# A change to a kernel

A Trainium2 kernel in raw Bass. Each change is traced through the code before it is run; then its result is given, and at the end why.

## The inputs

From the reference program:

~~~python
D_MODEL = 1024
BATCH = 1
SEQ = 256
DEPTH = 2
PLE_DIM = 256
GRID_W = 64
NA_HEADS = 8
NA_HEAD_DIM = 64
NA_ROWS = 8
NA_COLS = 16
NA_BAND = 2 * NA_COLS
NA_NCB = GRID_W // NA_COLS
NA_WIDTH = NA_HEADS * NA_HEAD_DIM
MLA_HEADS = 8
MLA_NOPE = 64
MLA_ROPE = 32
MLA_V = 64
MLA_Q_LORA = 768
MLA_KV_LORA = 256
MLA_WIDTH = MLA_HEADS * MLA_V
ROPE_THETA = 10000.0
Q_BLOCK = 128
N_IN = 3 * NA_WIDTH + MLA_Q_LORA + MLA_KV_LORA + MLA_ROPE + 2 * D_MODEL
D_FF = 2816
N_EXPERTS = 8
TOP_K = 2
D_FF_EXPERT = 3584
N_DENSE = (DEPTH + 1) // 2
N_MOE = DEPTH // 2
DEEPNORM_ALPHA = (2 * DEPTH) ** 0.25
DEEPNORM_BETA = (8 * DEPTH) ** -0.25
LN_EPS = 1e-5
RMS_EPS = 1e-6
MASK_VALUE = -1e30
DEPTH_2 = 1
HEAD_DIM = 64
N_HEADS_A = 4
N_HEADS_C = 4
N_HEADS_D = 4
CONV_CH = 4 * HEAD_DIM
CONV_K = 3
MIX_WIDTH = (N_HEADS_A + N_HEADS_C + N_HEADS_D) * HEAD_DIM + CONV_CH
N_GROUPS = MIX_WIDTH // HEAD_DIM
BLOCK = 128
CMP_LEN = 32
CMP_STRIDE = 16
CMP_HIDDEN = 256
SEL_BLOCK = 64
N_SELECT = 16
def setup_inputs(seed=0):
    out = dict(first_inputs(seed))
    for name, value in second_inputs(seed + 1).items():
        if name != "x":
            out[name + "_2"] = value
    return out
def setup_inputs(seed=0):
    import zlib
    import numpy as np
    out = dict(_drawn_inputs(seed))
    spreads = {}
    factors = {'b_gate': 8.0,
     'q_norm_g': 8.0,
     'w_uq': 2.714,
     'kv_norm_g': 8.0,
     'na_rpb': 8.0,
     'moe_b_router': 3.648,
     'b_gate_2': 8.0,
     'g_q_nsa_2': 8.0,
     'g_k_cmp_2': 8.0,
     'g_k_slc_2': 8.0,
     'g_k_win_2': 8.0,
     'pe_k_cmp_2': 7.783,
     'g_q_dil_2': 8.0,
     'g_k_dil_2': 8.0,
     'g_out_2': 3.729,
     'g_ffn_2': 4.663}
    for name, (base, spread) in spreads.items():
        noise = np.random.default_rng([zlib.crc32(name.encode()), seed]).standard_normal(out[name].shape)
        drawn = base * np.exp(spread * noise) if base else spread * noise
        out[name] = jnp.asarray(drawn.astype(out[name].dtype))
    for name, factor in factors.items():
        out[name] = (out[name] * factor).astype(out[name].dtype)
    return out
~~~

## The kernel

This version passes the check below. Parts that the changes do not touch are left out, as marked.

~~~python
from contextlib import ExitStack
import numpy as np
import concourse.bass as bass
from concourse import mybir
from concourse.alu_op_type import AluOpType as ALU
F32 = mybir.dt.float32
F32R = mybir.dt.float32r
I32 = mybir.dt.int32
U32 = mybir.dt.uint32
ACT = mybir.ActivationFunctionType
AX_X = mybir.AxisListType.X
P = 128
SEQ = 256
QT = SEQ // P
D = 1024
DT = D // P
# ... lines 17 to 61 left out
SLOTS, SLOT = 7, 4096
RING = SLOTS - 2
# ... lines 64 to 93 left out
SHORTS = 6
# ... lines 95 to 116 left out
    out, at = {}, 0
# ... lines 118 to 180 left out
def build(nc, t):
    with ExitStack() as ctx:
# ... lines 183 to 186 left out
        def parts(name, of, shape, first=0):
            return nc.alloc_sbuf_tensor_at(name, shape, F32R, offset=base_of[of] + 4 * first)
        def sem(name):
            return ctx.enter_context(nc.semaphore(name))
        ring = sb("weight_ring", [P, SLOTS, SLOT])
# ... lines 192 to 215 left out
        def tiles(ap, n):
            return ap.rearrange("p (t s) -> p t s", t=n)
# ... lines 218 to 221 left out
        ring_lo = [parts(f"weights_rest{i}", "weight_ring", [P, SLOT], SLOT * i) for i in range(SLOTS)]
        q_na, k_na, v_na, v_mla = [tiles(a, n) for a, n in zip(cut(arena_gate, [1024] * 4), (4, 4, QT, QT))]
# ... lines 224 to 227 left out
        alpha_ident = std[:, 0, 0:P]
        row_stats, row_mean, row_log, row_root = cut(tmp[:, 1, 0:32], [24, 4, 2, 2])
        merged_parts = [parts("merged_short", "arena_mla", [P, DT, SEQ]), parts("merged_rest", "arena_mla", [P, DT, SEQ], 2048)]
        gates = [work, z]
        q_nope, q_rope, k_nope, k_rope = cut(arena_mla, [NOPE_TILES * SEQ, ROPE_TILES * SEQ, NOPE_TILES * SEQ, SEQ])
        q_nope, q_rope, k_nope = tiles(q_nope, NOPE_TILES), tiles(q_rope, ROPE_TILES), tiles(k_nope, NOPE_TILES)
        o_na, o_mla = [tiles(a, 4) for a in cut(arena_o, [1024, 1024])]
# ... lines 235 to 241 stand in the diff
        ff_silu = arena_mla[:, 2048:3072].rearrange("p (b s) -> p b s", b=2)
        assert base_of["arena_o"] == base_of["work"] + 5 * 4 * DT * SEQ
        ff_x_both = parts("ffn_in_both", "work", [P, 6, DT * SEQ])[:, 0:6:5, :]
        ff_up = std[:, :, :].rearrange("p t s -> p (t s)")
        ff_x = [tiles(ff_x_both[:, i, :], DT) for i in range(2)]
        ff_h = [parts("ffn_hidden_short", "arena_mla", [P, 4, 2, SEQ]), parts("ffn_hidden_rest", "probs", [P, 4, 2, SEQ])]
        assert base_of["probsT"] == base_of["probs"] + 4 * QT * 2 * SEQ
        ff_w = [parts(f"ffn_weights_short{b}", "arena_gate", [P, 2048], 2048 * (1 - b)) for b in range(2)]
        x_tok = arena_bias[:, 0:2048].rearrange("p (t d) -> p t d", t=QT)
        GROUP_W = 4 * CAP
        x_hi = parts("tokens_short", "arena_mla", [P, DT, CAP])
        x_lo = parts("tokens_rest", "arena_mla", [P, DT, CAP], DT * CAP)
        h_hi = parts("hidden_short", "arena_gate", [P, 2, 4, CAP])
        h_lo = parts("hidden_rest", "arena_gate", [P, 2, 4, CAP], 2 * GROUP_W)
# ... lines 256 to 259 left out
        shorts = [parts(f"expert_short{i}", of, [P, 2048], first) for i, (of, first) in enumerate(
# ... lines 261 to 297 left out
        mix_x = [[parts(f"group{g}_short", "arena_mla", [P, 2, SEQ], at), parts(f"group{g}_rest", "arena_mla", [P, 2, SEQ], at + 512)]
# ... lines 299 to 326 left out
        act_tile_ready, act_tile_done = sem("act_tile_ready"), sem("act_tile_done")
        dve_tile_ready, dve_tile_done = sem("dve_tile_ready"), sem("dve_tile_done")
# ... lines 329 to 479 left out
        for at, (dmas, what) in enumerate(plan):
# ... lines 481 to 573 left out
        def _(sp):
# ... lines 575 to 583 left out
            def load_experts(turn):
# ... lines 585 to 591 left out
                def rest(e):
# ... lines 593 to 627 left out
        def _(pool):
            def load_bias(l):
                pool.dma_start(arena_bias[:, :], t["na_rpb"][l]).then_inc(bias_loaded, 16)
            def mask_bias(l):
                pool.wait_ge(bias_loaded, 16 * (l + 1))
                mask = const("na_mask").unsqueeze(1).to_broadcast([P, BIAS_ROWS, GRID_W])
                for h in range(NA_H):
                    nc.gpsimd.tensor_tensor(na_bias[:, h], na_bias[:, h], mask, ALU.add).then_inc(bias_masked, 1)
# ... lines 636 to 693 left out
            pool.wait_ge(dve_tile_done, keys_normed)
# ... lines 695 to 717 left out
        def _(pe):
# ... lines 719 to 725 left out
            def act_bank():
                i = n.a
                n.a += 1
                if i >= 2:
                    pe.wait_ge(act_tile_done, i - 1)
                return act_ps[i % 2]
            def dve_bank():
                i = n.d
                n.d += 1
                if i >= 2:
                    pe.wait_ge(dve_tile_done, i - 1)
                return dve_ps[i % 2]
# ... lines 738 to 745 left out
            def feature_tiles(what, w, rhs, tile=P, after=None):
                for j in range(w.shape[2] // tile):
                    out = act_bank() if what == "A" else dve_bank()
                    m = product(out[0:tile, 0:SEQ], cols(w, j * tile, (j + 1) * tile), rhs, after=after if j == 0 else None)
                    m.then_inc(act_tile_ready if what == "A" else dve_tile_ready, 1)
# ... lines 751 to 754 left out
            def norm_sum(matrix, src, after=None):
                product(act_bank()[:, 0:SEQ], [matrix] * len(src), src, after=after).then_inc(act_tile_ready, 1)
# ... lines 757 to 767 left out
            def attention(first, pairs, fill, turns=None):
                def scores(p):
# ... lines 770 to 774 left out
                    for i in range(QT):
                        tok = slice(i * P, (i + 1) * P)
                        for j, bank in zip(two, score_ps):
                            width = width_of(j, i)
                            m = nc.tensor.matmul(bank[:, i * SEQ:i * SEQ + width], j["q"][:, tok], j["k"][:, 0:width],
                                                 start=i == 0 or not j["rope"], stop=not j["rope"], skip_group_check=bool(j["rope"]))
                            if i == QT - 1 and not j["rope"]:
                                m.then_inc(scores_ready, 1)
                    for i in range(QT):
                        tok = slice(i * P, (i + 1) * P)
                        for j, bank in zip(two, score_ps):
                            if j["rope"]:
                                q, k = j["rope"]
                                m = nc.tensor.matmul(bank[:, i * SEQ:(i + 1) * SEQ], q[:, tok], k, start=False, stop=True,
                                                     skip_group_check=True)
                                if i == QT - 1:
                                    m.then_inc(scores_ready, 1)
                def turn(a):
# ... lines 793 to 798 left out
                    if turns is not None and a == 2 * first + 1:
                        pe.wait_ge(dve_tile_done, n.d)
# ... lines 801 to 809 left out
                def values(p):
# ... lines 811 to 815 left out
                    for i in range(tiles_k):
                        skip = i * P if two[0]["causal"] else 0
                        for b, j in enumerate(two):
                            m = nc.tensor.matmul(out_ps[j["at"], p % 2 * SEQ + skip:(p % 2 + 1) * SEQ], j["v"][i], probsT[0:ks, b, i, 0:SEQ - skip],
                                                 start=i == 0, stop=two[0]["causal"] or i == tiles_k - 1, skip_group_check=skip > 0)
# ... lines 821 to 839 left out
                    if p:
                        values(first + p - 1)
            def split_product(out, w, at, x_parts, first_k=0):
                short, rest = w
                steps = short.shape[1]
                for k in range(steps):
                    for i, (a, x_part) in enumerate(((short, 0), (short, 1), (rest, 0))):
# ... lines 847 to 852 stand in the diff
                    turned_residual(b, alpha_ident)
            def turned_residual(b, ident):
                for j in range(4):
                    nc.tensor.matmul(acc_ps[b][:, j * P:(j + 1) * P], x[:, b % 2 * 4 + j, b // 2 * P:(b // 2 + 1) * P],
                                     ident, start=j == 0, stop=False, skip_group_check=True)
            def merged_rows(l, after):
                for u in range(4):
                    block, c, _ = layer_units(l)[u]
                    pe.wait_ge(*layer_unit_split(l, u))
                    short, rest = tiles(ff_w[u % 2][:, :], 4), tiles(ring_lo[block % RING][:, c * 2048:(c + 1) * 2048], 4)
                    for i in range(QT):
                        for k in range(4):
                            if u < 2 and i == 0:
                                pe.wait_ge(*after(4 * c + k))
                            for p, (a, w) in enumerate(((0, short), (1, short), (0, rest))):
                                m = nc.tensor.matmul(acc_ps[2 * i + u // 2][:, :], merged_parts[a][:, 4 * c + k, i * P:(i + 1) * P], w[:, k, :],
                                                     start=False, stop=(c == 1 and k == 3 and p == 2), skip_group_check=True)
# ... lines 870 to 873 left out
            def ple_rows(l, after, beside=None, between=None):
                for i in range(4, 8):
# ... lines 876 to 879 left out
                    short, rest = tiles(ff_w[i % 2][:, :], 4), tiles(ring_lo[block % RING][:, c * 2048:(c + 1) * 2048], 4)
                    if c == 0:
                        banks = [act_bank(), act_bank()]
                    for r, bank in enumerate(banks):
                        for k in range(4):
                            if i < 6 and r == 0:
                                pe.wait_ge(*after(4 * c + k))
                            for p, (a, w) in enumerate(((0, short), (1, short), (0, rest))):
                                m = nc.tensor.matmul(bank[:, :], ff_x[a][:, 4 * c + k, r * P:(r + 1) * P], w[:, k, :],
                                                     start=(c == k == p == 0), stop=(c == 1 and k == 3 and p == 2))
                        if c:
                            m.then_inc(act_tile_ready, 1)
# ... lines 892 to 903 left out
            def half_terms(bank, w, at, k):
                short, rest = w
                both = ff_x_both[:, :, k * SEQ:(k + 1) * SEQ]
                if k:
                    nc.tensor.matmul(bank[:, 0:SEQ], rest[:, k, at], ff_x[0][:, k, :], start=False, stop=True, skip_group_check=True)
                m = nc.tensor.matmul(tiles(bank[:, :], 2), short[:, k, at], both, start=k == 0, stop=True,
                                     skip_group_check=k > 0)
                if k == 0:
                    nc.tensor.matmul(bank[:, 0:SEQ], rest[:, k, at], ff_x[0][:, k, :], start=False, stop=True, skip_group_check=True)
                return m
            def first_gate_tiles(w, after):
                for b in range(3):
                    turned_residual(b, const("ident"))
                banks = [act_bank(), act_bank()]
                for k in range(DT):
                    pe.wait_ge(*after(k))
                    for j, bank in enumerate(banks):
                        m = half_terms(bank, w, slice(j * P, (j + 1) * P), k)
                        if k == DT - 1:
                            m.then_inc(act_tile_ready, 1)
            def swiglu(f_tiles, after):
                units = ffn_units(f_tiles, n)
                for u, (kind, block, c, pair, _) in enumerate(units):
                    pe.wait_ge(ffn_w_split, n.unit + u + 1)
                    half = slice(c * 2048, (c + 1) * 2048)
                    short, rest = ff_w[u % 2][:, :], ring_lo[block % RING][:, half]
                    if kind == "w2":
                        pe.wait_ge(ffn_h_ready, n.pair + pair + 1)
                        short, rest = tiles(short, 2), tiles(rest, 2)
                        for b in range(4):
                            r, half = slice(b // 2 * P, (b // 2 + 1) * P), slice(b % 2 * 512, (b % 2 + 1) * 512)
                            for k in range(2):
                                for i, (w, h) in enumerate(((short, 0), (short, 1), (rest, 0))):
                                    m = nc.tensor.matmul(acc_ps[b][:, :], ff_h[h][:, pair % 4, k, r], w[:, k, half],
                                                         start=(pair == k == i == 0 and not after), stop=(2 * pair + k == f_tiles - 1 and i == 2),
                                                         skip_group_check=True)
# ... lines 940 to 943 left out
                    else:
                        short, rest = tiles(short, DT), tiles(rest, DT)
# ... lines 946 to 949 left out
                        for j in range(2):
# ... lines 951 to 954 left out
                            m.then_inc(act_tile_ready if kind == "w1" else dve_tile_ready, 1)
# ... lines 956 to 958 left out
            def experts(turn):
# ... lines 960 to 965 left out
                def up(it, kind, g, c):
# ... lines 967 to 976 left out
                    short, rest = tiles(shorts[u % SHORTS][:, :], 4), tiles(ring_lo[slot][:, half], 4)
# ... lines 978 to 988 left out
                def down(it, g, c):
# ... lines 990 to 996 left out
                    short, rest = tiles(shorts[u % SHORTS][:, :], 2), tiles(ring_lo[slot][:, half], 2)
# ... lines 998 to 1030 left out
                else:
                    pe.wait_ge(act_tile_done, n.a - 1)
                    pe.wait_ge(dve_tile_done, n.d)
# ... lines 1034 to 1049 left out
                for columns in range(2):
                    done = 0
                    for c in range(2):
# ... lines 1053 to 1056 left out
                        short, rest = tiles(shorts[u % SHORTS][:, :], 2), tiles(ring_lo[slot][:, half], 2)
                        for k in range(2):
                            for i, (h, w) in enumerate(((h_hi, short), (h_hi, rest), (h_lo, short))):
# ... lines 1060 to 1070 left out
            def first_latents(w, xs):
                banks = [dve_bank(), dve_bank()]
                def term(j, k):
                    m = nc.tensor.matmul(banks[j][:, 0:SEQ], w[:, k, j * P:(j + 1) * P], xs[k], start=k == 0, stop=k == DT - 1)
                    if k == DT - 1:
                        m.then_inc(dve_tile_ready, 1)
                for i, (k0, k1) in enumerate(zip(FIRST_CUTS, FIRST_CUTS[1:])):
# ... lines 1078 to 1094 left out
            for l in range(LAYERS):
                xs = k_tiles(x)
                for i, (c0, c1) in enumerate(lat_blocks(l)):
# ... lines 1098 to 1101 left out
                pe.wait_ge(in_x_split, 1 + DT * l)
                def in_weights(i):
                    block, c, _ = in_units(l)[i]
                    pe.wait_ge(in_w_split, (IN_UNITS + LAT_UNITS) * l + i + 1)
                    k = QLT if i in (6, 7, 8) else KVLT if i == 9 else DT
                    width = QLT * 256 if i in (6, 7, 8) else 2048
                    return tiles(in_w[i % 2][:, 0:width], k), tiles(ring_lo[block % RING][:, c * 2048:c * 2048 + width], k)
# ... lines 1109 to 1123 stand in the diff
                pe.wait_ge(latents_ready, 2 * l + 1)
                norm_sum(const("ones"), k_tiles(z, QLT))
                norm_sum(const("ones"), [z[:, QLT + i, :] for i in range(KVLT)])
                w = weights(DT, P)
                product(dve_bank()[:, 0:SEQ], cols(w, 0, P), xs).then_inc(dve_tile_ready, 1)
                banks = [act_bank() for _ in range(QT)]
                for c in range(2):
                    short, rest = in_weights(4 + c)
                    for i in range(QT):
                        for k in range(DT):
                            for p, (w, x_part) in enumerate(((short, 0), (short, 1), (rest, 0))):
                                m = nc.tensor.matmul(banks[i][:, c * 256:(c + 1) * 256], in_x[x_part][:, k, i * P:(i + 1) * P],
                                                     w[:, k, :], start=(k == p == 0), stop=(k == DT - 1 and p == 2))
                        if c:
                            m.then_inc(act_tile_ready, 1)
# ... lines 1139 to 1143 left out
                for i in (6, 7, 8):
                    w = in_weights(i)
                    for j in range(2):
                        split_product(act_bank()[:, 0:SEQ], w, slice(j * P, (j + 1) * P), lat_x).then_inc(act_tile_ready, 1)
                w = in_weights(9)
                n.block += 3
                for j in range(NOPE_TILES):
                    split_product(dve_bank()[:, 0:SEQ], w, slice(j * P, (j + 1) * P), lat_x, first_k=QLT).then_inc(dve_tile_ready, 1)
                pe.wait_ge(act_tile_done, queries_turned)
                nc.tensor.matmul(dve_bank()[:, :], const("turn"), q_rope, start=True, stop=True).then_inc(dve_tile_ready, 1)
                for i in range(QT):
                    bank = act_bank()
                    for k in range(KVLT):
                        for p, (a, part) in enumerate(((w[0], 0), (w[0], 1), (w[1], 0))):
                            m = nc.tensor.matmul(bank[:, :], lat_x[part][:, QLT + k, i * P:(i + 1) * P], a[:, k, D // 2:D],
                                                 start=(k == p == 0), stop=(k == KVLT - 1 and p == 2))
                    m.then_inc(act_tile_ready, 1)
                nc.tensor.matmul(dve_bank()[:, 0:SEQ], const("turn"), k_unturned, start=True, stop=True)\
                    .then_inc(dve_tile_ready, 1)
                heads_w = []
                def heads_tiles(o, j0, j1):
                    for j in range(j0, j1):
                        product(dve_bank()[:, 0:SEQ], cols(heads_w[-1], j * P, (j + 1) * P), k_tiles(o, 4)).then_inc(dve_tile_ready, 1)
                def beside_pair(p):
                    if p < layer_pairs:
                        w = in_weights(FIRST_GATE + p)
                        for j in range(2):
                            split_product(act_bank()[:, 0:SEQ], w, slice(j * P, (j + 1) * P), in_x).then_inc(act_tile_ready, 1)
# ... lines 1172 to 1184 left out
                for j in range(DT):
                    bank, at = dve_bank(), slice(j * P, (j + 1) * P)
                    for k in range(4):
                        if j == 0 and k % 2 == 0:
                            pe.wait_ge(heads_w_split, 2 * l + k // 2 + 1)
                        short = tiles(in_w[k // 2][:, :], 2)[:, k % 2, at]
                        for i, (w, o) in enumerate(((short, 0), (short, 1), (heads_rest[:, k, at], 0))):
                            m = nc.tensor.matmul(bank[:, 0:SEQ], w, o_x[o][:, k, :], start=(k == i == 0), stop=(k == 3 and i == 2))
                    m.then_inc(dve_tile_ready, 1)
# ... lines 1194 to 1198 left out
                def embedding(j0, j1):
                    for j in range(j0, j1):
                        half = slice(j // 2 * 512, (j // 2 + 1) * 512)
                        product(act_bank()[:, :], token_tiles(p_l, j % 2, 2), [w_ple[:, k, half] for k in range(2)])\
                            .then_inc(act_tile_ready, 1)
                embedding(0, 2)
                pe.wait_ge(dve_tile_done, n.d)
                turn_rows(2 * l, dve_ps + job_ps[0:2])
                embedding(2, 4)
                if l == 0:
# ... lines 1209 to 1211 left out
                    pe.wait_ge(dve_tile_done, n.d - 1)
# ... lines 1213 to 1215 left out
                else:
                    pe.wait_ge(x_ready, DT * (2 * l + 1))
                    def logits_by_expert():
                        product(dve_bank()[0:EXPERTS, 0:SEQ], [param("router_w")[:, 8 * k:8 * k + 8] for k in range(DT)], k_tiles(x))\
                            .then_inc(dve_tile_ready, 1)
                    def logits_turned():
                        pe.wait_ge(dve_tile_done, n.d)
# ... lines 1223 to 1226 left out
                        m.then_inc(dve_tile_ready, 1)
                        turn_x(lambda i: acc_ps[i], x_turned)
                    def places():
                        pe.wait_ge(sel_ready, 1)
                        bank = dve_bank()
                        nc.tensor.matmul(bank[:, 0:8], const("before"), sel[:, 0, 0:EXPERTS], start=True, stop=True)
                        product(bank[:, 8:16], [const("ones"), const("before")], [sel[:, i, 0:EXPERTS] for i in range(QT)])
                        product(bank[:, 16:24], [const("ones")] * QT, [sel[:, i, 0:EXPERTS] for i in range(QT)])\
                            .then_inc(dve_tile_ready, 1)
# ... lines 1236 to 1257 left out
            def two_tiles(bank, lhs, ready, after=None):
                for j in range(2):
                    m = product(bank[:, j * SEQ:(j + 1) * SEQ], [a[:, j * P:(j + 1) * P] for a in lhs], zs, after=None if j else after)
                m.then_inc(ready, 1)
            def token_major(rhs, width):
# ... lines 1263 to 1265 left out
                m.then_inc(act_tile_ready, 1)
            def head_mean_of(squares, count, ready=None):
                bank = act_bank()
                if ready:
                    pe.wait_ge(*ready)
                nc.tensor.matmul(bank[:, 0:count], const("head_mean"), squares, start=True, stop=True)\
                    .then_inc(act_tile_ready, 1)
# ... lines 1273 to 1281 left out
            def split_tiles(u):
# ... lines 1283 to 1285 left out
                m.then_inc(act_tile_ready, 1)
            def split_rows(u):
# ... lines 1288 to 1293 left out
                m.then_inc(act_tile_ready, 1)
            two_tiles(dve_bank(), in2_cols(in2_w, 0, "qa"), dve_tile_ready, lambda k: (rms_ready, k + 1))
            product(dve_bank()[:, 0:SEQ], two_columns("ksa"), zs).then_inc(dve_tile_ready, 1)
            head_mean_of(sq_q, 512, (head_squares_ready, 1))
            product(act_bank()[:, 0:SEQ], two_columns("kca"), zs).then_inc(act_tile_ready, 1)
# ... lines 1299 to 1303 left out
            def stick_scores():
                pe.wait_ge(act_tile_done, conv_inputs - 3)
                windows = compress()
                for pair in range(2):
# ... lines 1308 to 1310 left out
                    for i in range(QT):
                        for h, bank in zip((2 * pair, 2 * pair + 1), banks):
                            m = nc.tensor.matmul(bank[:, i * SEQ:(i + 1) * SEQ - i * P], kc[rows(h), pair, i * P:(i + 1) * P],
                                                 qc[rows(h), pair, i * P:SEQ], start=True, stop=True)
                            if i == QT - 1:
                                m.then_inc(dve_tile_ready, 1)
                for _ in windows:
                    pass
            def stick_sums(pair):
                pe.wait_ge(stick_soft, pair + 1)
                for h in (2 * pair, 2 * pair + 1):
# ... lines 1322 to 1325 left out
                    nc.tensor.matmul(bank[:, SEQ:STICK], const("from_here"), second, start=True, stop=True)\
                        .then_inc(dve_tile_ready, 1)
            def stick_values():
# ... lines 1329 to 1335 left out
                m.then_inc(dve_tile_ready, 1)
            def compress():
# ... lines 1338 to 1340 left out
                for k in range(16):
                    if k == STICK_FILL:
                        yield
                    for at, bank, win, w in zip(hid_at, banks, (win_k, win_v), (w_k, w_v)):
                        m = nc.tensor.matmul(bank[at, 0:CMP_HID], win[:, k, :], w[:, k, :], start=k == 0, stop=k == 15)
                        if k == 15:
                            m.then_inc(act_tile_ready, 1)
            def turn_hidden():
                pe.wait_ge(act_tile_done, n.a)
                for at in hid_at:
# ... lines 1351 to 1354 left out
                    m.then_inc(act_tile_ready, 1)
            def compressed():
# ... lines 1357 to 1360 left out
                product(bank[0:N_CMP, HD:2 * HD], [hid[:, 2 + i, :] for i in range(2)], k_tiles(w2_v, 2)).then_inc(act_tile_ready, 1)
            mix_w = []
            def mix(group, js):
# ... lines 1364 to 1367 left out
                for j in js:
                    for i in range(2):
# ... lines 1370 to 1372 left out
                        m = nc.tensor.matmul(mix_ps[j // 2][:, j % 2 * SEQ:(j % 2 + 1) * SEQ], mix_w[j // 4][:, k, j % 4 * P:(j % 4 + 1) * P],
                                             work[:, k, :], start=first and i == 0 and j % 2 == 0, stop=last and i == 1,
                                             skip_group_check=True)
                    if last and j % 2:
                        m.then_inc(mix_ready, 1)
            def split_mix(group, js, u):
# ... lines 1379 to 1382 left out
                short, rest = tiles(mix_w_parts[u], 4), tiles(ring_lo[block % RING][:, c * 2048:(c + 1) * 2048], 4)
                for j in js:
                    for i in range(2):
                        for p, (w, part) in enumerate(((short, 0), (short, 1), (rest, 0))):
                            m = nc.tensor.matmul(mix_ps[j // 2][:, j % 2 * SEQ:(j % 2 + 1) * SEQ],
                                                 w[:, 2 * group + i - 4 * c, j % 4 * P:(j % 4 + 1) * P], mix_x[group][part][:, i, :],
                                                 start=first and i == p == 0 and j % 2 == 0, stop=last and i == 1 and p == 2,
                                                 skip_group_check=True)
                    if last and j % 2:
                        m.then_inc(mix_ready, 1)
            def side(p):
# ... lines 1394 to 1415 left out
                elif p == 6:
# ... lines 1417 to 1419 left out
                    pe.wait_ge(dve_tile_done, n.d - 1)
                    mix(GROUP_CONV, range(2 - 2 * held, 4 - 2 * held))
                    pe.wait_ge(dve_tile_done, n.d)
# ... lines 1423 to 1442 left out
        def _(act):
            n = Counts()
            def ready():
                i = n.a
                n.a += 1
                act.wait_ge(act_tile_ready, i + 1)
                return act_ps[i % 2]
# ... lines 1450 to 1475 left out
            def attention(first, pairs, fill, between=None, turns=None):
# ... lines 1477 to 1488 left out
                def copy(a):
                    j = jobs[a]
                    act.wait_ge(probsT_ready, a + 1)
                    if a >= 2:
                        act.wait_ge(pv_ready, a // 2)
                    ks, width = min(P, j["keys"]), sum(SEEN) if j["causal"] else len(j["v"]) * SEQ
                    nc.scalar.activation(probsT[0:ks, a % 2, :, :].rearrange("p t s -> p (t s)")[:, 0:width],
                                         (turns[a % 2] if turns else turn_ps)[0:ks, 0:width], ACT.Copy).then_inc(probsT_copied, 1)
# ... lines 1497 to 1606 left out
            for l in range(LAYERS):
# ... lines 1608 to 1610 left out
                act.wait_ge(dve_tile_done, d_tiles + QLT + KVLT)
# ... lines 1612 to 1753 left out
            act.wait_ge(dve_tile_ready, d_tiles + 1)
            square(flat(sq_q), dve_ps[d_tiles % 2][:, :], head_squares_ready)
            act.wait_ge(dve_tile_ready, d_tiles + 2)
# ... lines 1757 to 1766 left out
            def stick_logs(pair):
                act.wait_ge(dve_tile_done, d_stick + 2 * pair + 2)
# ... lines 1769 to 1776 left out
            def stick_exp(pair):
                act.wait_ge(dve_tile_done, d_stick + 6 + 2 * pair)
# ... lines 1779 to 1789 left out
            def side(p):
# ... lines 1791 to 1819 left out
                elif p == 5:
# ... lines 1821 to 1823 left out
                    bank = ready()
# ... lines 1825 to 1832 left out
                elif p == 6:
                    act.wait_ge(dve_tile_done, d_stick + 9)
# ... lines 1835 to 1859 left out
            for i, (j0, j1) in enumerate(LAST_STEPS):
# ... lines 1861 to 1871 left out
        def _(dve):
# ... lines 1873 to 1875 left out
            def ready():
                i = n.d
                n.d += 1
                dve.wait_ge(dve_tile_ready, i + 1)
                return dve_ps[i % 2]
            def step(ins):
                n.step += 1
                ins.then_inc(dve_step, 1)
# ... lines 1884 to 1889 stand in the diff
                m = V.bn_stats(row_stats[:, 6 * b:6 * b + 6], src)
                if b % 2:
                    step(m)
                    V.bn_aggr(row_mean[:, b - 1:b + 1], row_stats[:, 6 * b - 6:6 * b + 6]).then_inc(row_spread, 1)
            def rows_normalised(norm, i, src):
                dve.wait_ge(row_roots, QT * norm + i + 1)
                for b in (2 * i, 2 * i + 1):
                    V.tensor_scalar(row_part(b), src(b), row_mean[:, 2 * i:2 * i + 1], row_root[:, i:i + 1], ALU.subtract, ALU.mult)\
                        .then_inc(rows_normed[i], 1)
            def second_norm(l, summed, order=range(4)):
                for i, b in enumerate(order):
                    dve.wait_ge(*summed(i))
                    V.tensor_tensor(row_part(b), row_part(b), acc_ps[b][:, :], ALU.add).then_inc(z_ready, 1)
# ... lines 1903 to 1933 left out
            def output(p):
# ... lines 1935 to 1937 left out
                if j["add"]:
                    dve.wait_ge(out_copied, p)
                    V.tensor_tensor(j["out"], j["out"], src, ALU.add).then_inc(out_copied, 1)
                else:
                    V.tensor_copy(j["out"], src).then_inc(out_copied, 1)
            def attention(first, pairs, between=None, fill=None, ahead=None, lag=1):
                def maxima(a):
# ... lines 1945 to 1953 left out
                    if j["vis"] is not None:
                        step(V.tensor_tensor(probs[:, b, :, 0:ks], src[:, :, 0:ks], j["bias"], ALU.add))
                        src = probs[:, b, :, 0:ks]
                    if j["causal"]:
                        for i in range(QT):
                            m = V.tensor_tensor_reduce(probs[:, b, i, 0:SEEN[i]], src[:, i, 0:SEEN[i]], j["bias"][:, i, 0:SEEN[i]],
                                                       1.0, MASKED, ALU.add, ALU.max, rinv[:, b, i:i + 1])
# ... lines 1961 to 2012 left out
            def halves_of(bank):
                return bank[:, :].rearrange("p (h s) -> p s h", h=2)
            a_tiles = [0]
            def act_ready():
                i = a_tiles[0]
                a_tiles[0] += 1
                dve.wait_ge(act_tile_ready, i + 1)
# ... lines 2020 to 2079 left out
            def swiglu(units):
                w_first = [sem_value for kind, _, _, pair, (_, sem_value) in units if kind == "w2" and pair == 0][0]
                for u, (kind, _, _, pair, _) in enumerate(units):
                    h = ff_silu[:, pair % 2, :]
                    if kind == "w1":
                        if n.pair >= 2:
                            dve.wait_ge(ffn_h_ready, n.pair - 1)
                        for j in range(2):
                            bank = act_ready()
                            V.tensor_reduce(h[:, j * SEQ:(j + 1) * SEQ], halves_of(bank), AX_X, ALU.add).then_inc(act_tile_done, 1)
                    elif kind == "w3":
                        if n.pair >= 1:
                            dve.wait_ge(ffn_h_full, n.pair)
                        for j in range(2):
                            bank = ready()
                            V.tensor_reduce(ff_up[:, j * SEQ:(j + 1) * SEQ], halves_of(bank), AX_X, ALU.add).then_inc(dve_tile_done, 1)
                        dve.wait_ge(dve_tile_done, n.d)
# ... lines 2097 to 2100 left out
                    if kind == "w3":
                        if pair >= 4:
                            dve.wait_ge(down_used, w_first + pair - 4)
                        short, rest = [a[:, pair % 4].rearrange("p f s -> p (f s)") for a in ff_h]
                        dve.wait_ge(ffn_h_full, n.pair)
                        V.tensor_copy(short, h).then_inc(ffn_h_short, 1)
                        dve.wait_ge(ffn_h_short, n.pair)
                        V.tensor_tensor(rest, h, short, ALU.subtract).then_inc(ffn_h_ready, 1)
# ... lines 2109 to 2113 left out
            def router():
                V.tensor_copy(expert_logits, ready()[0:EXPERTS, 0:SEQ]).then_inc(dve_tile_done, 1)
                bank = ready()
                V.tensor_tensor(logits, tiles(bank[:, 0:16], QT),
                                param("router_b").unsqueeze(1).to_broadcast([P, QT, 8]), ALU.add).then_inc(dve_tile_done, 1)
                dve.wait_ge(dve_tile_done, n.d)
# ... lines 2120 to 2132 left out
                V.tensor_tensor(sel[:, :, :], onehot[:, 0], onehot[:, 1], ALU.add).then_inc(sel_ready, 1)
                bank = ready()
                V.tensor_tensor(pos, tiles(bank[:, 0:16], QT), tiles(const("first_row"), QT), ALU.add)
                V.tensor_reduce(route[:, 12:13], bank[:, 16:24], AX_X, ALU.max).then_inc(dve_tile_done, 1)
                dve.wait_ge(dve_tile_done, n.d)
# ... lines 2138 to 2160 left out
            def experts(turn):
# ... lines 2162 to 2171 left out
                def last_rows(it, u):
# ... lines 2173 to 2180 left out
                    if u in ROWS_SUMMED:
# ... lines 2182 to 2184 left out
                        V.scalar_tensor_tensor(own, x_rows, g[:, i:i + 1], own, ALU.mult, ALU.add).then_inc(y_weighed, 1)
                        dve.wait_ge(y_weighed, QT * turn + i + 1)
                        V.scalar_tensor_tensor(own, side_rows[:, :], g[:, 2 + i:3 + i], own, ALU.mult, ALU.add)\
# ... lines 2188 to 2214 left out
            for l in range(LAYERS):
                if l:
                    for j in range(DT + 1):
                        if j < DT:
                            dve.wait_ge(x_ready, DT * (2 * l - 1) + j + 1)
                            V.tensor_copy(in_x[0][:, j, :], x[:, j, :]).then_inc(in_x_short, 1)
                        if j >= 1:
                            dve.wait_ge(in_x_short, 1 + j)
                            V.tensor_tensor(in_x[1][:, j - 1, :], x[:, j - 1, :], in_x[0][:, j - 1, :], ALU.subtract)\
                                .then_inc(in_x_split, 1)
# ... lines 2225 to 2231 stand in the diff
                        elif j in (5, 7):
                            split_in_w(l, 0 if j == 5 else 1)
                    elif j == 1:
                        for here in x_here:
                            dve.wait_ge(here, 16)
                        V.tensor_copy(in_x[0][:, :, :], x[:, :, :]).then_inc(in_x_short, 1)
                    elif j == 3:
                        dve.wait_ge(in_x_short, 1)
                        V.tensor_tensor(in_x[1][:, :, :], x[:, :, :], in_x[0][:, :, :], ALU.subtract).then_inc(in_x_split, 1)
                    elif j in (5, 6):
                        split_in_w(l, j - 5)
# ... lines 2243 to 2249 stand in the diff
                if l == 0:
                    dve.wait_ge(consts_loaded, 32)
                act_tiles(4 + 2)
                dve.wait_ge(lat_root_ready, 2 * l + 2)
                for j in range(QLT + KVLT):
                    if j < QLT:
                        g, r = param("q_norm_g")[:, l * QLT + j:l * QLT + j + 1], std[:, 1, :]
                    else:
                        g, r = param("kv_norm_g")[:, l * KVLT + j - QLT:l * KVLT + j - QLT + 1], tmp[:, 1, :]
                    m = V.scalar_tensor_tensor(lat[:, j, :], lat[:, j, :], g, r, ALU.mult, ALU.mult)
                step(m)
                V.tensor_copy(lat_x[0][:, :, :], lat[:, :, :]).then_inc(lat_short_ready, 1)
                in_rest(l, 6)
                dve.wait_ge(lat_short_ready, l + 1)
                V.tensor_tensor(lat_x[1][:, :, :], lat[:, :, :], lat_x[0][:, :, :], ALU.subtract).then_inc(latents_ready, 1)
                for i in (7, 8, 9):
                    in_rest(l, i)
                for j in range(NOPE_TILES):
                    copy(k_nope[:, j, :])
# ... lines 2269 to 2271 left out
                V.tensor_tensor(tmp[:, :, :], tiles(ready()[:, :], ROPE_TILES), sin, ALU.mult)
                step(V.tensor_tensor(q_rope, q_rope, cos, ALU.mult))
                V.tensor_tensor(q_rope, q_rope, tmp[:, :, :], ALU.add).then_inc(dve_tile_done, 1)
                dve.wait_ge(dve_tile_done, n.d)
                V.tensor_tensor(tmp[:, 0, :], ready()[:, 0:SEQ], const("sin"), ALU.mult)
                step(V.tensor_tensor(tmp[:, 1, :], k_unturned, const("cos"), ALU.mult))
                V.tensor_tensor(k_rope, tmp[:, 1, :], tmp[:, 0, :], ALU.add).then_inc(dve_tile_done, 1)
                dve.wait_ge(dve_tile_done, n.d)
# ... lines 2280 to 2288 left out
                for j in range(DT):
                    V.tensor_tensor(merged[:, j, :], ready()[:, 0:SEQ], gates[0][:, j, :], ALU.mult).then_inc(dve_tile_done, 1)
# ... lines 2291 to 2306 left out
                def merged_first(j):
                    dve.wait_ge(dve_tile_done, merged_at + j + 1)
# ... lines 2309 to 2313 left out
                for j in range(DT):
                    step(V.tensor_tensor(tmp[:, j % 2, :], ready()[:, 0:SEQ], gates[1][:, j, :], ALU.mult))
                    V.tensor_tensor(merged[:, j, :], merged[:, j, :], tmp[:, j % 2, :], ALU.add).then_inc(dve_tile_done, 1)
# ... lines 2317 to 2376 left out
                else:
# ... lines 2378 to 2380 left out
                    with dve.If(more > 0):
                        for turn in range(1, PASSES):
                            dve.wait_ge(y_summed, QT * turn)
                            for i, b in enumerate(PUT_ORDER):
                                dve.wait_ge(last_scattered, 4 * (turn - 1) + i + 1)
                                V.tensor_tensor(z[:, 2 * b:2 * b + 2, :], z[:, 2 * b:2 * b + 2, :], tiles(acc_ps[b][:, :], 2),
                                                ALU.add).then_inc(turn_added, 1)
                            dve.wait_ge(turn_added, 4 * turn)
                            V.tensor_scalar(last_place, last_place, -float(CAP), None, ALU.add).then_inc(place_moved, 1)
# ... lines 2390 to 2398 left out
            for j in range(DT):
# ... lines 2400 to 2402 left out
                V.tensor_scalar(x[:, j, :], (dve_ps + job_ps[0:2])[j // 2][:, j % 2 * SEQ:(j % 2 + 1) * SEQ], param("ln2_g")[:, at],
                                param("ln2_b")[:, at], ALU.mult, ALU.add).then_inc(x_ready, 1)
# ... lines 2405 to 2410 left out
            V.tensor_copy(in_x[0][:, :, :], z[:, :, :]).then_inc(in2_x_short, 1)
            dve.wait_ge(in2_x_short, 1)
            V.tensor_tensor(in_x[1][:, :, :], z[:, :, :], in_x[0][:, :, :], ALU.subtract).then_inc(in2_x_split, 1)
# ... lines 2414 to 2434 left out
            m.then_inc(dve_tile_done, 1)
            bank = ready()
            dve.wait_ge(head_roots_ready, 2)
            by_gain(kk[:, 0, :], bank[:, 0:SEQ], param("g_k_direct"), sq_kk).then_inc(dve_tile_done, 1)
# ... lines 2439 to 2451 left out
            def stick_soft_of(pair):
                dve.wait_ge(stick_log, pair + 1)
                at, to = [a[:, 2 * pair:2 * pair + 2, :] for a in (stick_z, stick_work)]
                V.scalar_tensor_tensor(to, at, 0.0, to, ALU.max, ALU.add).then_inc(stick_soft, 1)
            def stick_left(pair):
                for h in (2 * pair, 2 * pair + 1):
                    V.tensor_tensor(stick_z[:, h, :], stick_z[:, h, :], ready()[:, 0:STICK], ALU.subtract)\
                        .then_inc(dve_tile_done, 1)
# ... lines 2460 to 2471 left out
            def split_group(i, group):
                short, rest = mix_x[group]
                normed = work[:, 2 * group:2 * group + 2, :]
                dve.wait_ge(group_normed, 2 * (i + 1))
                V.tensor_copy(short[:, :, :], normed).then_inc(mix_x_short, 1)
                dve.wait_ge(mix_x_short, i + 1)
                V.tensor_tensor(rest[:, :, :], normed, short[:, :, :], ALU.subtract).then_inc(mix_x_split, 1)
            def between(p):
# ... lines 2480 to 2483 left out
                elif p == 4:
                    for h in range(C_H):
                        V.tensor_tensor(stick_z[:, h, :], ready()[:, 0:STICK], const2["past"], ALU.add)\
                            .then_inc(dve_tile_done, 1)
# ... lines 2488 to 2536 left out
            for i, (j0, j1) in enumerate(LAST_STEPS):
# ... lines 2538 to 2540 left out
                if i == 1:
                    dve.wait_ge(x_mixed_squared, 2)
                    step(V.tensor_tensor(z[:, 0:2, :], z[:, 0:2, :], z[:, 2:4, :], ALU.add))
                    V.tensor_tensor(z[:, 0, :], z[:, 0, :], z[:, 1, :], ALU.add).then_inc(x_folded, 1)
# ... lines 2545 to 2562 left out
def lay_out(inputs):
# ... lines 2564 to 2571 left out
    parts = {
# ... lines 2573 to 2619 left out
~~~

## The check

Each version is built for the chip and then run in the instruction-level simulator with its race detector on. The run must end, and the outputs must be finite and agree with the reference within bounds. A version can fail by a data race, a semaphore race, a deadlock, NaN or inf, wrong values, a read of memory that it has not written, or a refusal by the build. The simulator fills memory that was never written with NaN and refuses most reads of bytes that still belong to an earlier tile.

## Change 1, to the kernel above

~~~diff
--- before.py
+++ after.py
@@ -235,7 +235,8 @@
         na_bias = arena_bias[:, :].rearrange("p (h j c) -> p h j c", h=NA_H, j=BIAS_ROWS)
         lat, merged = work, work
         k_unturned = z[:, 0, :]
-        in_x = [parts(name, "weight_ring", [P, DT, SEQ], SLOT * RING + 2048 * i) for i, name in enumerate(("layer_in_short", "layer_in_rest"))]
+        in_x_both = parts("layer_in_both", "weight_ring", [P, 2, DT * SEQ], SLOT * RING)
+        in_x = [tiles(in_x_both[:, i, :], DT) for i in range(2)]
         lat_x = [parts("latents_short", "arena_o", [P, DT, SEQ]), parts("latents_rest", "probs", [P, DT, SEQ])]
         o_x = [parts("heads_short", "probs", [P, 4, SEQ]), parts("heads_rest", "probs", [P, 4, SEQ], 4 * SEQ)]
         in_w = [parts(f"layer_weights_short{b}", "weight_ring", [P, 2048], SLOT * (RING + 1) + 2048 * b) for b in range(2)]
@@ -847,6 +848,14 @@
                         m = nc.tensor.matmul(out, a[:, k, at], x_parts[x_part][:, first_k + k, :], start=(k == i == 0),
                                              stop=(k == steps - 1 and i == 2))
                 return m
+            def split_halves(bank, w, at):
+                short, rest = w
+                for k in range(DT):
+                    m = nc.tensor.matmul(tiles(bank[:, :], 2), short[:, k, at], in_x_both[:, :, k * SEQ:(k + 1) * SEQ],
+                                         start=k == 0, stop=True, skip_group_check=k > 0)
+                    m = nc.tensor.matmul(bank[:, 0:SEQ], rest[:, k, at], in_x[0][:, k, :], start=False, stop=True,
+                                         skip_group_check=True)
+                return m
             def residual_rows(l):
                 pe.wait_ge(alpha_ready, l + 1)
                 for b in range(4):
@@ -1109,15 +1118,16 @@
                 for i in range(-LAT_UNITS if l else 0, 0):
                     w = in_weights(i)
                     for j in range(2):
-                        split_product(dve_bank()[:, 0:SEQ], w, slice(j * P, (j + 1) * P), in_x).then_inc(dve_tile_ready, 1)
+                        split_halves(dve_bank(), w, slice(j * P, (j + 1) * P)).then_inc(dve_tile_ready, 1)
                 if l:
                     n.block += 2
                 for i in range(4):
                     w = in_weights(i)
                     for j in range(2):
-                        bank = act_bank() if i < 2 else dve_bank()
-                        split_product(bank[:, 0:SEQ], w, slice(j * P, (j + 1) * P), in_x)\
-                            .then_inc(act_tile_ready if i < 2 else dve_tile_ready, 1)
+                        if i < 2:
+                            split_product(act_bank()[:, 0:SEQ], w, slice(j * P, (j + 1) * P), in_x).then_inc(act_tile_ready, 1)
+                        else:
+                            split_halves(dve_bank(), w, slice(j * P, (j + 1) * P)).then_inc(dve_tile_ready, 1)
                 n.block += 2
                 if l == 0:
                     pe.wait_ge(consts_loaded, 32)
@@ -1884,6 +1894,8 @@
                 dve.wait_ge(dve_step, n.step)
             def copy(out, rows=slice(0, P), width=SEQ):
                 V.tensor_copy(out, ready()[rows, 0:width]).then_inc(dve_tile_done, 1)
+            def halves_added(out):
+                V.tensor_reduce(out, halves_of(ready()), AX_X, ALU.add).then_inc(dve_tile_done, 1)
             def row_part(b):
                 return z_rows[:, b // 2, b % 2 * 512:(b % 2 + 1) * 512]
             def row_spread_of(b, src):
@@ -2225,7 +2237,10 @@
                     dve.wait_ge(rows_cleared, ROWS_CLEAR)
                     dve.wait_ge(y_stored, 16)
                 for j in range(QLT + KVLT):
-                    copy(lat[:, j, :])
+                    if l and j >= 2:
+                        halves_added(lat[:, j, :])
+                    else:
+                        copy(lat[:, j, :])
                     if l:
                         if j in (0, 3):
                             latent_rest(l, -2 if j == 0 else -1)
@@ -2243,7 +2258,7 @@
                 for i in (2, 3):
                     split_in_w(l, i)
                 for j in range(4):
-                    copy(k_na[:, j, :])
+                    halves_added(k_na[:, j, :])
                     if j % 2:
                         split_in_w(l, 4 + j // 2)
                 copy(k_unturned)
~~~

### Trace

1. The hunks, in order.
- Hunk 1: the two tensors `layer_in_short` and `layer_in_rest` become one F32R tensor `in_x_both`, [P, 2, 2048], in `weight_ring` at `SLOT * RING`; `in_x` becomes two views of it.
- Hunk 2: new `split_halves` on PE: per k one matmul over a whole bank, one over columns 0:256.
- Hunk 3: latent units (l = 1) and units i = 2, 3 use `split_halves` on `dve_bank()`, signalling `dve_tile_ready`; i = 0, 1 stay on `act_bank()`.
- Hunk 4: new `halves_added` on DVE: `tensor_reduce` over `halves_of(ready())`, incrementing `dve_tile_done`.
- Hunk 5: the `lat` drain uses `halves_added` when `l and j >= 2`, else `copy`.
- Hunk 6: the four `k_na` tiles use `halves_added`.

2. Do the bytes move? SLOT * RING = 4096 * 5 = 20480 elements. The old parts sat at 20480 and 22528, each 8 * 256 = 2048 long. `in_x_both[:, 0, :]` covers 20480..22527 and `[:, 1, :]` covers 22528..24575. `in_w` begins at 4096 * 6 = 24576. The addresses are unchanged and no space is added. The printed writers (`tensor_copy(in_x[0]...)`, `tensor_tensor(in_x[1]...)`, and the later pair behind `in2_x_short`) go through `in_x`, so they now write under the name `layer_in_both`, the name the new read uses.

3. Is the new read ordered after those writes? PE runs `pe.wait_ge(in_x_split, 1 + DT * l)` before any `in_weights` unit: 1 for l = 0, 9 for l = 1. DVE increments `in_x_split` once at l = 0, j == 3, and eight times in the `if l:` loop, giving 9. Each increment rides on the write of `in_x[1]`, which itself follows a wait on `in_x_short`. Both halves are complete at that wait.

4. Are the operands legal? The moving operand is [128, 2, 256] with step 2048 elements, inside one row of 4096, giving 512 columns. The output `tiles(bank[:, :], 2)` is 512 fp32, one bank. `stop=True` on every matmul marks last_mm, which the Trainium skill, "PSUM — Partial Sum Buffer", says has no effect on the written-bits. The same page allows VectorE one PSUM tensor input; `tensor_reduce` has one, and writes to SBUF. `short` has 8 k-tiles of 256 columns (`width` 2048, `k = DT`) for i = 2, 3 and negative i, matching `range(DT)`.

5. Accumulation in `split_halves`. k = 0: the first matmul has `start=True`, clears the bank's bits and writes columns 0:512 (short·x_short | short·x_rest). The second has `start=False` and adds rest·x_short on columns 0:256, whose bits are set. k = 1..7 add to both halves. The sum of the halves equals the three terms of `split_product`. The increment is on the last matmul, and the Trainium skill, "TensorE: Matmul & The Clock Gate", states that matmuls complete in program order. A bank so filled is right only when both halves are summed.

6. Semaphore counts. Each `split_halves` call takes one `dve_bank()` and gives one `dve_tile_ready`; each `halves_added` takes one `ready()` and gives one `dve_tile_done`. The counts equal those of the replaced calls. `dve_bank` waits `dve_tile_done >= i - 1`, and that increment is on the instruction that reads bank i % 2, so the wider write at columns 256:512 stays behind the reader of the whole bank.

7. `k_na`. PE units i = 2, 3 with j = 0, 1 give four halved tiles; DVE drains four with `halves_added`. `halves_of` views "p (h s) -> p s h" and reduces h, output [P, 256]. The next PE tile on the DVE side is the `product` with `weights(DT, P)`, drained by the unchanged `copy(k_unturned)`. The pairing holds in both layers.

8. `lat`, layer 0. `l` is 0, so all eight tiles (QLT + KVLT = 768/128 + 256/128 = 6 + 2) are copied, and `range(0, 0)` issues no latent unit. Nothing changes here.

9. `lat`, layer 1. Does the threshold `j >= 2` match the number of tiles that are not halved? DVE drains eight tiles. PE produces them first in the `lat_blocks(l)` loop, then in `range(-LAT_UNITS, 0)` with two tiles per unit, so the first 8 - 2 * LAT_UNITS tiles are plain. The threshold 2 needs LAT_UNITS = 3. The value of `LAT_UNITS` and the body of the `lat_blocks` loop are left out.

10. What the printed lines say of the unit count.
- DVE calls `latent_rest(l, -2 if j == 0 else -1)` at j = 0 and j = 3: indices -2 and -1 only.
- `split_in_w(l, 0 if j == 5 else 1)` follows at j = 5 and 7. Unit 0 uses `in_w[0]`, which unit -2 also uses (-2 % 2 = 0). With two units, unit -2 makes tiles 4 and 5, and `in_w[0]` is free right after j = 5; unit -1 makes tiles 6 and 7, and `in_w[1]` is free after j = 7. The call points fit.
- With three units, unit -3 makes tiles 2 and 3 from `in_w[1]`, and unit -1 may overwrite `in_w[1]` only after j = 3. That fits the call at j = 3, and units -2 and -1 still make tiles 4, 5 and 6, 7, so j = 5 and 7 fit as well.

11. The two readings must be separated. The first bullet of step 10 suggests two units, but two units would leave both buffers free from the start, with no reason in the printed code for holding unit -1 until exactly j = 3. Three units explain j = 3 as the release of `in_w[1]` by unit -3. The block count decides further: `if l: n.block += 2` after the latent units. Printed rates are four units per two blocks (i = 0..3), so a block can hold two units (`c * 2048` in a slot of 4096). Two latent units fill one block; three units span two blocks. Whether, together with a two-tile plain part, four halves fill two blocks exactly, the printed lines do not show. The counts agree with LAT_UNITS = 3, with unit -3 split in lines that are left out.

12. Run layer 1 with three units. j = 0, 1: plain tiles in columns 0:256, copied. j = 2, 3: unit -3, banks alternate, summed. j = 4, 5: unit -2. j = 6, 7: unit -1, summed. All six halved tiles meet `halves_added`, and no plain tile has stale columns 256:512 added to it.

13. Neighbours on DVE. `halves_added` writes `lat[:, j, :]` and `k_na[:, j, :]` where `copy` did, with the same increment, so `act.wait_ge(dve_tile_done, d_tiles + QLT + KVLT)` still covers the `lat` writes. The following `latent_rest` and `split_in_w` bodies are left out. No wait was removed by the diff.

14. Weighing. Addresses, names, flags and counts close in steps 2 to 7. The riskiest new access is `halves_added(lat[:, j, :])` at j = 2, 3 of layer 1, which would add stale columns and give wrong values if only two units existed. The lines `if j in (0, 3)` and `n.block += 2` point to three units and close it. The version is expected to pass.

Verdict before the run: it passes the check (chance of passing: 77 in 100).

### Result

The version passed the check. It also gave the right result on a Trainium2 chip.

## Why change 1 passed

A near version read memory that it had not written, or went out of bounds:

~~~text
RuntimeError: Attempt to read data for sbuf tensor layer_in_both_60 (id: 35) accessed memory that's potentially conflicting with
  - layer_in_short_58 (line 188, 
~~~

From that version to this one:

~~~diff
--- before.py
+++ after.py
@@ -236,6 +236,6 @@
         lat, merged = work, work
         k_unturned = z[:, 0, :]
-        in_x = [parts(name, "weight_ring", [P, DT, SEQ], SLOT * RING + 2048 * i) for i, name in enumerate(("layer_in_short", "layer_in_rest"))]
         in_x_both = parts("layer_in_both", "weight_ring", [P, 2, DT * SEQ], SLOT * RING)
+        in_x = [tiles(in_x_both[:, i, :], DT) for i in range(2)]
         lat_x = [parts("latents_short", "arena_o", [P, DT, SEQ]), parts("latents_rest", "probs", [P, DT, SEQ])]
         o_x = [parts("heads_short", "probs", [P, 4, SEQ]), parts("heads_rest", "probs", [P, 4, SEQ], 4 * SEQ)]
~~~

The weakest place is the moving operand of `split_halves`, `in_x_both[:, :, k * SEQ:(k + 1) * SEQ]`, a read under the new name `layer_in_both`. The rule comes from the message: most reads through one tensor are refused where the bytes were last written through another tensor allocated over them.

The near version allocated `layer_in_both` at `SLOT * RING` and kept `layer_in_short` and `layer_in_rest` over the same elements, 20480..24575. DVE's `tensor_copy(in_x[0]...)` wrote under `layer_in_short`, and the read of `layer_in_both` was refused as conflicting with `layer_in_short_58`. The message names no instruction; the reader is likely the first wide matmul of `split_halves`.

The line `in_x = [tiles(in_x_both[:, i, :], DT) for i in range(2)]` makes both halves views of the one tensor, so writers and readers share a name. `pe.wait_ge(in_x_split, 1 + DT * l)` orders the read after the writes. Both versions address the same bytes behind that wait, so the near version would likely have read right data on a chip (not run).

The sums hold because only the k = 0 wide matmul has `start=True`, covering all 512 columns, and every later matmul adds onto set bits, as the Trainium skill, "PSUM — Partial Sum Buffer", describes.

The trace in hindsight. Step 2 decided it: the writers go through `in_x`, hence under `layer_in_both`, the name the near version's message turns on.

Steps 9 to 12 rested on left-out lines: LAT_UNITS = 3 was inferred from `if j in (0, 3)` and `n.block += 2`, not printed. The right values support it: with two units, tiles 2 and 3 of layer 1 would have had stale columns 256:512 added. Step 11's "four halves fill two blocks exactly" was an open point that the result does not settle. Step 13 relied on the unprinted bodies of `latent_rest` and `split_in_w`. Step 14 ranked the threshold as riskiest; the near version failed at the name.

To carry over. When a change adds a wider SBUF tensor over bytes that already have names, check that the writers of those bytes go through views of the new tensor before its first read. When a product is left as two halves of a PSUM bank, count that each such bank meets a summing drain and each plain bank a drain that does not add the other half, such as a copy.
